# Row-half weight tiles for the modulation, attention-output and second conv projections, with the matching matmul loops and completion counts

A Trainium2 kernel in raw Bass, reviewed for correctness before it was run.

## The reference

~~~python
import jax, jax.numpy as jnp
from jax import lax
import numpy as np
D_MODEL = 1024
BATCH = 1
SEQ = 128
DEPTH = 2
DEC_BATCH = 1
DEC_SEQ = 128
PAST_LEN = 128
GRID_W = 64
N_EVEN = (DEPTH + 1) // 2
N_ODD = DEPTH // 2
POOL_WINDOWS = (2, 4, 8, 16)
POOL_GROUPS = 4
POOL_GROUP_DIM = D_MODEL // 8
POOL_DIM = POOL_GROUPS * POOL_GROUP_DIM
HEAD_DIM = 64
N_Q_HEADS = (D_MODEL // 2) // HEAD_DIM
N_KV_HEADS = 2
Q_PER_KV = N_Q_HEADS // N_KV_HEADS
Q_DIM = N_Q_HEADS * HEAD_DIM
KV_DIM = N_KV_HEADS * HEAD_DIM
ATTN_WINDOW = 128
ATTN_BLOCK = 128
ATTN_SCALE = HEAD_DIM ** -0.5
ROPE_BASE = 10000.0
ROPE_AXIS_DIM = HEAD_DIM // 2
IN_AB = POOL_DIM + Q_DIM + 2 * KV_DIM
MIX_AB = POOL_DIM + Q_DIM
CONV_DIM = D_MODEL
CONV_WIDTH = 31
N_GROUPS = 4
EXPERTS_PER_GROUP = 4
N_EXPERTS = N_GROUPS * EXPERTS_PER_GROUP
TOP_K_IN_GROUP = 2
EXPERT_HIDDEN = D_MODEL // 2
EPS = 1e-6
NEG_BIG = -1e30
kernel_name = "hybrid_pool_swa_conformer_hmoe_dit_step"
def rmsnorm(x, g):
    xf = x.astype(jnp.float32)
    y = xf * lax.rsqrt(jnp.mean(xf * xf, axis=-1, keepdims=True) + EPS)
    return (y * g.astype(jnp.float32)).astype(x.dtype)
def layernorm(x, g, b):
    xf = x.astype(jnp.float32)
    mu = jnp.mean(xf, axis=-1, keepdims=True)
    var = jnp.mean(jnp.square(xf - mu), axis=-1, keepdims=True)
    y = (xf - mu) * lax.rsqrt(var + EPS) * g.astype(jnp.float32) + b.astype(jnp.float32)
    return y.astype(x.dtype)
def modulation(cond, w_ada, b_ada):
    m = jax.nn.silu(cond) @ w_ada + b_ada
    return jnp.split(m[:, None, :], 6, axis=-1)
def centred_mean(u, window):
    n = u.shape[1]
    lo = window // 2
    hi = window - lo - 1
    uf = u.astype(jnp.float32)
    cs = jnp.concatenate([jnp.zeros_like(uf[:, :1]), jnp.cumsum(uf, axis=1)], axis=1)
    t = jnp.arange(n)
    start = jnp.clip(t - lo, 0, n)
    end = jnp.clip(t + hi + 1, 0, n)
    total = cs[:, end] - cs[:, start]
    count = (end - start).astype(jnp.float32)[None, :, None]
    return (total / count).astype(u.dtype)
def pool_mixer(u, w_pool, pool_scale):
    b, n, _ = u.shape
    ug = u.reshape(b, n, POOL_GROUPS, POOL_GROUP_DIM)
    pooled = jnp.stack([centred_mean(ug[:, :, g], w) - ug[:, :, g]
                        for g, w in enumerate(POOL_WINDOWS)], axis=2)
    mixed = jnp.einsum('bngc,gcd->bngd', pooled, w_pool)
    return mixed.reshape(b, n, POOL_DIM) * pool_scale
def axial_rope_tables(n):
    rows = n // GRID_W
    t = jnp.arange(rows * GRID_W)
    row = (t // GRID_W).astype(jnp.float32)
    col = (t % GRID_W).astype(jnp.float32)
    inv = ROPE_BASE ** (-jnp.arange(0, ROPE_AXIS_DIM, 2, dtype=jnp.float32) / ROPE_AXIS_DIM)
    def table(p):
        ang = p[:, None] * inv[None, :]
        ang = jnp.concatenate([ang, ang], axis=-1)
        return jnp.cos(ang)[None, :, None, :], jnp.sin(ang)[None, :, None, :]
    return table(row), table(col)
def rotate(x, cos, sin):
    half = x.shape[-1] // 2
    rot = jnp.concatenate([-x[..., half:], x[..., :half]], axis=-1)
    return x * cos + rot * sin
def apply_axial_rope(x, tables):
    (cr, sr), (cc, sc) = tables
    xf = x.astype(jnp.float32)
    xr = rotate(xf[..., :ROPE_AXIS_DIM], cr, sr)
    xc = rotate(xf[..., ROPE_AXIS_DIM:], cc, sc)
    return jnp.concatenate([xr, xc], axis=-1).astype(x.dtype)
def split_ab(proj):
    b, n, _ = proj.shape
    a = proj[..., :POOL_DIM]
    q = proj[..., POOL_DIM:POOL_DIM + Q_DIM].reshape(b, n, N_Q_HEADS, HEAD_DIM)
    k = proj[..., POOL_DIM + Q_DIM:POOL_DIM + Q_DIM + KV_DIM].reshape(b, n, N_KV_HEADS, HEAD_DIM)
    v = proj[..., POOL_DIM + Q_DIM + KV_DIM:].reshape(b, n, N_KV_HEADS, HEAD_DIM)
    return a, q, k, v
def sink_logits(sink, shape):
    s = sink.astype(jnp.float32).reshape((1,) * (len(shape) - 4) + (N_KV_HEADS, Q_PER_KV, 1, 1))
    return jnp.broadcast_to(s, shape[:-1] + (1,))
def context_attention(q, k, v, sink):
    b, l = q.shape[0], q.shape[1]
    qg = q.reshape(b, l, N_KV_HEADS, Q_PER_KV, HEAD_DIM)
    s = jnp.einsum('bqhgd,bkhd->bhgqk', qg, k).astype(jnp.float32) * ATTN_SCALE
    p = jax.nn.softmax(jnp.concatenate([s, sink_logits(sink, s.shape)], axis=-1), axis=-1)[..., :-1]
    o = jnp.einsum('bhgqk,bkhd->bqhgd', p.astype(v.dtype), v)
    return o.reshape(b, l, Q_DIM)
def latent_window_attention(q, k, v, ck, cv, sink):
    b, n = q.shape[0], q.shape[1]
    nb = n // ATTN_BLOCK
    lc = ck.shape[1]
    qb = q.reshape(b, nb, ATTN_BLOCK, N_KV_HEADS, Q_PER_KV, HEAD_DIM)
    def band(x):
        xp = jnp.pad(x, ((0, 0), (ATTN_BLOCK, ATTN_BLOCK), (0, 0), (0, 0)))
        xp = xp.reshape(b, nb + 2, ATTN_BLOCK, N_KV_HEADS, HEAD_DIM)
        return jnp.concatenate([xp[:, :-2], xp[:, 1:-1], xp[:, 2:]], axis=2)
    kw, vw = band(k), band(v)
    blk = jnp.arange(nb)[:, None]
    qpos = blk * ATTN_BLOCK + jnp.arange(ATTN_BLOCK)[None, :]
    kpos = (blk - 1) * ATTN_BLOCK + jnp.arange(3 * ATTN_BLOCK)[None, :]
    valid = ((jnp.abs(qpos[:, :, None] - kpos[:, None, :]) <= ATTN_WINDOW)
             & (kpos[:, None, :] >= 0) & (kpos[:, None, :] < n))
    s_loc = jnp.einsum('bnqhgd,bnkhd->bnhgqk', qb, kw).astype(jnp.float32) * ATTN_SCALE
    s_loc = jnp.where(valid[None, :, None, None], s_loc, NEG_BIG)
    s_ctx = jnp.einsum('bnqhgd,bkhd->bnhgqk', qb, ck).astype(jnp.float32) * ATTN_SCALE
    p = jax.nn.softmax(jnp.concatenate([s_loc, s_ctx, sink_logits(sink, s_loc.shape)], axis=-1), axis=-1)
    wl = 3 * ATTN_BLOCK
    p_loc = p[..., :wl].astype(v.dtype)
    p_ctx = p[..., wl:wl + lc].astype(v.dtype)
    o = (jnp.einsum('bnhgqk,bnkhd->bnqhgd', p_loc, vw)
         + jnp.einsum('bnhgqk,bkhd->bnqhgd', p_ctx, cv))
    return o.reshape(b, n, Q_DIM)
def even_mixer_context(h, w_in, w_pool, pool_scale, sink, w_out):
    a, q, k, v = split_ab(h @ w_in)
    y = jnp.concatenate([pool_mixer(a, w_pool, pool_scale), context_attention(q, k, v, sink)], axis=-1)
    return y @ w_out, k, v
def even_mixer_latent(h, ck, cv, w_in, w_pool, pool_scale, sink, w_out):
    a, q, k, v = split_ab(h @ w_in)
    tables = axial_rope_tables(h.shape[1])
    q = apply_axial_rope(q, tables)
    k = apply_axial_rope(k, tables)
    y = jnp.concatenate([pool_mixer(a, w_pool, pool_scale),
                         latent_window_attention(q, k, v, ck, cv, sink)], axis=-1)
    return y @ w_out
def conformer_conv(h, w1, b1, w_dw, b_dw, ln_g, ln_b, w2, b2):
    u = h @ w1 + b1
    u = u[..., :CONV_DIM] * jax.nn.sigmoid(u[..., CONV_DIM:])
    u = lax.conv_general_dilated(u, w_dw[:, None, :], window_strides=(1,),
                                 padding=[(CONV_WIDTH // 2, CONV_WIDTH // 2)],
                                 dimension_numbers=('NWC', 'WIO', 'NWC'),
                                 feature_group_count=CONV_DIM) + b_dw
    u = jax.nn.silu(layernorm(u, ln_g, ln_b))
    return u @ w2 + b2
def hierarchical_moe(h, w_grp, w_exp, w1, w3, w2):
    b, n, d = h.shape
    t = h.reshape(b * n, d)
    g_prob = jax.nn.softmax((t @ w_grp).astype(jnp.float32), axis=-1)
    g_idx = jnp.argmax(g_prob, axis=-1)
    g_w = jnp.take_along_axis(g_prob, g_idx[:, None], axis=-1)
    e_logits = jnp.einsum('td,gde->tge', t, w_exp).astype(jnp.float32)
    e_logits = jnp.take_along_axis(e_logits, g_idx[:, None, None], axis=1)[:, 0]
    top_v, top_i = lax.top_k(e_logits, TOP_K_IN_GROUP)
    e_w = jax.nn.softmax(top_v, axis=-1) * g_w
    expert = g_idx[:, None] * EXPERTS_PER_GROUP + top_i
    gate = jnp.sum(jax.nn.one_hot(expert, N_EXPERTS, dtype=jnp.float32) * e_w[..., None], axis=1)
    hg = jnp.einsum('td,edf->tef', t, w1)
    hu = jnp.einsum('td,edf->tef', t, w3)
    a = jax.nn.silu(hg) * hu * gate[..., None].astype(t.dtype)
    y = jnp.einsum('tef,efd->td', a, w2)
    return y.reshape(b, n, d)
def setup_inputs(seed: int = 0) -> dict:
    key = jax.random.key(seed)
    ks = iter(jax.random.split(key, 40))
    def nrm(shape, scale):
        return jax.random.normal(next(ks), shape, jnp.float32) * scale
    D = D_MODEL
    return {
        "x_prompt": nrm((BATCH, SEQ, D), 1.0),
        "x_sample": nrm((DEC_BATCH, DEC_SEQ, D), 1.0),
        "cache_k": nrm((DEC_BATCH, N_EVEN, PAST_LEN, N_KV_HEADS, HEAD_DIM), 1.0),
        "cache_v": nrm((DEC_BATCH, N_EVEN, PAST_LEN, N_KV_HEADS, HEAD_DIM), 1.0),
        "c": nrm((DEC_BATCH, D), 1.0),
        "c_ctx": nrm((D,), 1.0),
        "w_ada": nrm((DEPTH, D, 6 * D), 0.5 * D ** -0.5),
        "b_ada": nrm((DEPTH, 6 * D), 0.02),
        "norm_mix_g": 1.0 + nrm((DEPTH, D), 0.05),
        "norm_ffn_g": 1.0 + nrm((DEPTH, D), 0.05),
        "w_in_ab": nrm((N_EVEN, D, IN_AB), D ** -0.5),
        "pool_w": nrm((N_EVEN, POOL_GROUPS, POOL_GROUP_DIM, POOL_GROUP_DIM), POOL_GROUP_DIM ** -0.5),
        "pool_scale": 1.0 + nrm((N_EVEN, POOL_DIM), 0.1),
        "attn_sink": nrm((N_EVEN, N_Q_HEADS), 0.5),
        "w_out_ab": nrm((N_EVEN, MIX_AB, D), MIX_AB ** -0.5),
        "conv_w1": nrm((N_ODD, D, 2 * CONV_DIM), D ** -0.5),
        "conv_b1": nrm((N_ODD, 2 * CONV_DIM), 0.02),
        "conv_dw": nrm((N_ODD, CONV_WIDTH, CONV_DIM), CONV_WIDTH ** -0.5),
        "conv_dw_b": nrm((N_ODD, CONV_DIM), 0.02),
        "conv_ln_g": 1.0 + nrm((N_ODD, CONV_DIM), 0.05),
        "conv_ln_b": nrm((N_ODD, CONV_DIM), 0.02),
        "conv_w2": nrm((N_ODD, CONV_DIM, D), CONV_DIM ** -0.5),
        "conv_b2": nrm((N_ODD, D), 0.02),
        "router_grp": nrm((DEPTH, D, N_GROUPS), D ** -0.5),
        "router_exp": nrm((DEPTH, N_GROUPS, D, EXPERTS_PER_GROUP), D ** -0.5),
        "moe_w1": nrm((DEPTH, N_EXPERTS, D, EXPERT_HIDDEN), D ** -0.5),
        "moe_w3": nrm((DEPTH, N_EXPERTS, D, EXPERT_HIDDEN), D ** -0.5),
        "moe_w2": nrm((DEPTH, N_EXPERTS, EXPERT_HIDDEN, D), EXPERT_HIDDEN ** -0.5),
        "final_g": 1.0 + nrm((D,), 0.05),
    }
def reference(x_prompt, x_sample, cache_k, cache_v, c, c_ctx, w_ada, b_ada, norm_mix_g, norm_ffn_g,
              w_in_ab, pool_w, pool_scale, attn_sink, w_out_ab, conv_w1, conv_b1, conv_dw, conv_dw_b,
              conv_ln_g, conv_ln_b, conv_w2, conv_b2, router_grp, router_exp, moe_w1, moe_w3, moe_w2,
              final_g):
    def channel_mixer(x, l, shift, scale, gate):
        h = rmsnorm(x, norm_ffn_g[l]) * (1 + scale) + shift
        return x + gate * hierarchical_moe(h, router_grp[l], router_exp[l], moe_w1[l], moe_w3[l], moe_w2[l])
    def odd_mixer(h, o):
        return conformer_conv(h, conv_w1[o], conv_b1[o], conv_dw[o], conv_dw_b[o],
                              conv_ln_g[o], conv_ln_b[o], conv_w2[o], conv_b2[o])
    x = x_prompt
    ks, vs = [], []
    for l in range(DEPTH):
        sh1, sc1, g1, sh2, sc2, g2 = modulation(c_ctx[None, :], w_ada[l], b_ada[l])
        h = rmsnorm(x, norm_mix_g[l]) * (1 + sc1) + sh1
        if l % 2 == 0:
            e = l // 2
            y, k, v = even_mixer_context(h, w_in_ab[e], pool_w[e], pool_scale[e], attn_sink[e], w_out_ab[e])
            ks.append(k)
            vs.append(v)
        else:
            y = odd_mixer(h, l // 2)
        x = x + g1 * y
        x = channel_mixer(x, l, sh2, sc2, g2)
    y_prompt = rmsnorm(x, final_g)
    state_k = jnp.stack(ks, axis=1)
    state_v = jnp.stack(vs, axis=1)
    x = x_sample
    for l in range(DEPTH):
        sh1, sc1, g1, sh2, sc2, g2 = modulation(c, w_ada[l], b_ada[l])
        h = rmsnorm(x, norm_mix_g[l]) * (1 + sc1) + sh1
        if l % 2 == 0:
            e = l // 2
            y = even_mixer_latent(h, cache_k[:, e], cache_v[:, e], w_in_ab[e], pool_w[e], pool_scale[e],
                                  attn_sink[e], w_out_ab[e])
        else:
            y = odd_mixer(h, l // 2)
        x = x + g1 * y
        x = channel_mixer(x, l, sh2, sc2, g2)
    y_sample = rmsnorm(x, final_g)
    return (y_prompt, y_sample, state_k, state_v)
_drawn_inputs = setup_inputs
def setup_inputs(seed=0):
    import zlib
    import numpy as np
    out = dict(_drawn_inputs(seed))
    spreads = {}
    factors = {'cache_k': 3.814,
     'cache_v': 3.112,
     'attn_sink': 38.298,
     'conv_b1': 8.0,
     'conv_dw_b': 6.477,
     'conv_ln_g': 4.683,
     'conv_ln_b': 8.0,
     'conv_b2': 6.939}
    for name, (base, spread) in spreads.items():
        noise = np.random.default_rng([zlib.crc32(name.encode()), seed]).standard_normal(out[name].shape)
        drawn = base * np.exp(spread * noise) if base else spread * noise
        out[name] = __import__('jax').numpy.asarray(drawn.astype(out[name].dtype))
    for name, factor in factors.items():
        out[name] = (out[name] * factor).astype(out[name].dtype)
    return out
~~~

## The kernel before

This version passed the check below.

Parts that the change does not touch are left out, as marked.

~~~python
from contextlib import ExitStack
import numpy as np
import concourse.bass as bass
from concourse import mybir
from concourse.bass import IndirectOffsetOnAxis
P = 128
ALU = mybir.AluOpType
ACT = mybir.ActivationFunctionType
F32 = mybir.dt.float32
AX = mybir.AxisListType
D = 1024
DC = D // P
TG = 128
NT = 2 * TG
HD = 64
NH = 8
NE = 16
FF = 512
FC = FF // P
EPS = 1e-6
SCALE = HD ** -0.5
TAPS = 31
HALF = TAPS // 2
UL = TG + 2 * HALF
WINDOWS = (2, 4, 8, 16)
APAD = 8
AL = TG + 2 * APAD
PE_CHUNKS = (4, 5, 6, 7)
TAP_CHUNKS = 4
QUAD = 4
QUADS = (TAPS + 1) // QUAD
QL = TG + TAPS + 1 - QUAD
STAGGER = 15
GLU_AT = (15, 24, 32, 41, 50, 59, 70)
# ... lines 35 to 45 left out
SLOTS = 6
PAIRS = NE // 2
CAP = 64
LIMITS = (CAP + 0.5, 2 * CAP + 0.5)
TW = 512
C_ID, C_ROT, C_COS, C_SIN, C_CNT, C_SEL, C_IOTA, C_UPPER, C_FIRST, C_QUAD = (
    0, 128, 256, 384, 512, 1024, 1036, 1164, 1292, 1296)
C_TOKEN = 1296 + P // QUAD
C_W = C_TOKEN + 2
NOWHERE = 2 * NT
FETCHED = NE // 2 - 1
V_NMIX, V_NFFN, V_FIN, V_CB1, V_DWB, V_LNG, V_LNB, V_CB2, V_PSC, V_CCTX, V_C = (
    0, 16, 32, 40, 56, 64, 72, 80, 88, 92, 100)
V_ROWS = 108
# ... lines 60 to 64 left out
ADA_ROOT = (ada_keys(0, 5), ada_keys(1, 5))
ADA_ROUTE_0 = ada_keys(1, 0, 1)
ADA_CONV = ada_keys(1, 2, 3)
ADA_LAYERNORM = ada_keys(1, 4)
ADA_GROUPS = (ADA_SCALE_0, ADA_SHIFT_0, ADA_PROJ_0, ADA_SOFTMAX_0, ADA_ROUTE_0, ADA_ROOT[0], ADA_CONV,
              ADA_LAYERNORM, ADA_ROOT[1])
ADA = {key: n for n, keys in enumerate(ADA_GROUPS) for key in keys}
ADA_MOST = max(len(keys) for keys in ADA_GROUPS)
# ... lines 73 to 78 left out
STREAM = weight_stream()
TILE = {key: n for n, key in enumerate(STREAM)}
SPARE, BENCH, BACK = SLOTS, SLOTS + 1, SLOTS + 2
# ... lines 82 to 102 left out
SLOT, TURN, BEFORE = place_tiles()
def backbone(nc, x_prompt, x_sample, cache_k, cache_v, c, c_ctx, w_ada, b_ada, norm_mix_g, norm_ffn_g,
# ... lines 105 to 107 left out
    with ExitStack() as ctx:
        def sb(name, shape, dt=F32):
            return ctx.enter_context(nc.sbuf_tensor(name, shape, dt))
        def sem(name):
            return ctx.enter_context(nc.semaphore(name))
        ps = ctx.enter_context(nc.psum_tensor("ps", [P, 8, 512], F32))
# ... lines 114 to 288 left out
        cn_ready = sem("cn_ready")
        cs_ready = sem("cs_ready")
        yb_ready = sem("yb_ready")
        route_done = sem("route_done")
# ... lines 293 to 310 left out
        sil_ready = [sem(f"sil_ready_round{r}") for r in range(2)]
        hid_ready = [sem(f"hid_ready_round{r}") for r in range(2)]
        turn_done = [sem(f"turn_done_round{r}") for r in range(2)]
        hidT_lo = [sem(f"hidT_lo_round{r}") for r in range(2)]
        hidT_hi = [sem(f"hidT_hi_round{r}") for r in range(2)]
        hid_done = [sem(f"hid_done_round{r}") for r in range(2)]
        ysel_done = [sem(f"ysel_done_round{r}") for r in range(2)]
        ysel_lo = [sem(f"ysel_lo_round{r}") for r in range(2)]
        ysel_hi = [sem(f"ysel_hi_round{r}") for r in range(2)]
        round_done = [sem(f"round_done{r}") for r in range(2)]
        pick_back = sem("pick_back")
        gdiag_ready = sem("gdiag_ready")
        gatebc_done = sem("gatebc_done")
        gatebc_ready = sem("gatebc_ready")
        dense_done = sem("dense_done")
        hperm_done = sem("hperm_done")
        hperm_ready = sem("hperm_ready")
        dense_sil_ready = sem("dense_sil_ready")
        dense_act_ready = sem("dense_act_ready")
        picked = [sem(f"picked_round{r}") for r in range(2)]
        gated = sem("gated")
        picked_back = sem("picked_back")
        rest_ready = sem("rest_ready")
        out_t = sem("out_t")
        out_ready = [sem(f"out_ready{g}") for g in range(2)]
        s_out = sem("s_out")
        def place(n):
            return ring[:, SLOT[n], :] if SLOT[n] < SLOTS else (spare, bench, back)[SLOT[n] - SLOTS]
        def wtile(key):
            w = place(TILE[key])
            return w.rearrange("p (k n) -> p k n", k=FC if key[0] == "w2" else DC)
        def landed(eng, key):
            n = TILE[key]
            eng.wait_ge(slot_full[SLOT[n]], 16 * TURN[n])
        def used(eng, key):
            eng.wait_ge(tiles_used, TILE[key] + 1)
        def product(eng, done, kind, l, k):
            if k % 4 < 2:
                eng.wait_ge(done, k // 4 + 1)
            else:
                used(eng, (kind, l, k // 4))
        SOURCE = {
            "ada": lambda l, n: w_ada[l, :, n * TW:(n + 1) * TW],
            "in": lambda l, n: w_in_ab[0, :, n * TW:min((n + 1) * TW, 1280)],
            "out": lambda l, n: w_out_ab[0, :, n * TW:(n + 1) * TW],
            "cw1": lambda l, n: conv_w1[0, :, n * TW:(n + 1) * TW],
            "cw2": lambda l, n: conv_w2[0, :, n * TW:(n + 1) * TW],
        }
        LAST_IN = ("in", 0, 2)
        pe_at, act_at, dve_at = {}, {}, {}
        block = ctx.enter_context(nc.Block())
        @block.sync
        def _(sp):
            def load(key):
                n = TILE[key]
                src = SOURCE[key[0]](key[1], key[2])
                width = src.shape[1]
                dst = place(n)[:, 0:DC * width].rearrange("p (k n) -> p k n", k=DC)
                if BEFORE[n] is not None:
                    sp.wait_ge(tiles_used, BEFORE[n] + 1)
                sp.dma_start(dst, src.rearrange("(k p) n -> p k n", p=P)).then_inc(slot_full[SLOT[n]], 16)
            for g, x in enumerate((x_prompt, x_sample)):
                sp.dma_start(xtok[:, g, :], x[0]).then_inc(s_x, 16)
            sp.wait_ge(small_issued, 2)
            for key in STREAM[:TILE["w1", 0, 0]]:
                load(key)
            def load_experts(l):
                first = TILE["w1", l, 0]
                def expert_tile(i, t, expert):
                    n = first + SLOTS * i + t
                    dst = place(n).rearrange("p (k n) -> p k n", k=FC if t >= 4 else DC)
                    src = (moe_w1, moe_w3, moe_w2)[t // 2][l, expert].rearrange("(p k) n -> p k n", p=P)
                    sp.dma_start(dst, src).then_inc(slot_full[SLOT[n]], 16)
                for i in range(PAIRS):
                    for t in range(SLOTS):
                        n = first + SLOTS * i + t
                        if BEFORE[n] is not None:
                            sp.wait_ge(tiles_used, BEFORE[n] + 1)
                        elif SLOT[n] == BENCH and l == 0:
                            sp.wait_ge(pv_done, 1)
                            sp.wait_ge(s_out, 32)
                        elif SLOT[n] == SPARE:
                            sp.wait_ge(pool_done, 1)
                        elif SLOT[n] == BENCH:
                            sp.wait_ge(dconv_done, len(PE_CHUNKS))
                        else:
                            sp.wait_ge(htok_ready, 4 * l + 4)
                        expert_tile(i, t, 2 * i + t % 2)
            load_experts(0)
            for key in STREAM[TILE["w2", 0, NE - 1] + 1:TILE["w1", 1, 0]]:
                load(key)
            load_experts(1)
            for g, y in enumerate((y_prompt, y_sample)):
                sp.wait_ge(out_ready[g], 2)
                sp.dma_start(y[0], xtok[:, g, :]).then_inc(s_out, 16)
            sp.wait_ge(s_out, 64)
        @block.tensor
        def _(pe):
            def mm(out, lhsT, rhs, start=True, stop=True):
                return nc.tensor.matmul(out, lhsT, rhs, start=start, stop=stop, skip_group_check=True)
            def ada_rows(keys, j):
                landed(pe, keys[j])
                w = wtile(keys[j])
                if j == 0 and ADA[keys[0]]:
                    pe.wait_ge(part_ready, ADA[keys[0]])
                at = 2 * (ADA_MOST - 1 - j)
                for k in range(DC):
                    q = 32 * (k % 4)
                    last = mm(ps_part[q:q + 32, :], csil[:, k, at:at + 32], w[:, k, :], j == 0 and k < 4, True)
                last.then_inc(tiles_used, 1)
            def ada_turn(keys):
                n, a, b = ADA[keys[0]], keys[0][2], keys[-1][2] + 1
                pe.wait_ge(part_ready, n + 1)
                for m in range(4):
                    last = mm(ps_ada4[:, m, a:b, :], part[:, n % 2, m * P:(m + 1) * P], sel[:, 0:2 * (b - a)])
                last.then_inc(mod_done, 1)
            def ada(keys):
                for j in range(len(keys)):
                    ada_rows(keys, j)
                ada_turn(keys)
            def column_sums(dst, src, ready, count, done):
                for k in range(DC):
                    pe.wait_ge(ready, count(k))
                    last = mm(dst, ones[:, :], src[:, k, :], k == 0, k == DC - 1)
                last.then_inc(done, 1)
            def norm_sum(n, k):
                pe.wait_ge(sq_ready, DC * n + k + 1)
                last = mm(ps_norm, ones[:, :], sq[:, k, :], k == 0, k == DC - 1)
                if k == DC - 1:
                    last.then_inc(ss_done, 1)
            def norm_sums(n, start=0):
                for k in range(start, DC):
                    norm_sum(n, k)
            pe.wait_ge(s_cst, 16)
            pe.wait_ge(s_x, 32)
            for k in range(DC):
                for g in range(2):
                    last = nc.tensor.transpose(psx[:, k, g * TG:(g + 1) * TG], xtok[:, g, k * P:(k + 1) * P],
                                               ident)
                if k % 2:
# ... lines 451 to 463 left out
            norm_sums(0)
            ada(ADA_SCALE_0)
            pe.wait_ge(mod_taken, 1)
            pe.wait_ge(s_rows_dw, 16 * (QUAD + 1))
# ... lines 468 to 475 left out
            last.then_inc(dw_turned, 1)
            ada(ADA_SHIFT_0)
            def project(key, out, ready=None):
                landed(pe, key)
                w = wtile(key)
                for m in range(4):
                    for k in range(DC):
                        if ready is not None and m == 0:
                            pe.wait_ge(ready, k + 1)
                        last = mm(out(m), w[:, k, m * P:(m + 1) * P], hT[:, k, :], k == 0, k == DC - 1)
                last.then_inc(tiles_used, 1)
            project(("in", 0, 0), lambda m: psx[:, m, :], h_ready)
            project(("in", 0, 1), lambda m: psx[:, 4 + m, :])
            landed(pe, LAST_IN)
            pe.wait_ge(dw_ready, 1)
            w = place(TILE[LAST_IN])[:, 0:DC * 2 * P].rearrange("p (k n) -> p k n", k=DC)
            for k in range(DC):
                mm(ps[:, 4, 0:NT], w[:, k, 0:P], hT[:, k, :], k == 0, k == DC - 1)
            for k in range(DC):
                mm(ps[:, 5, 0:2 * P], hT[:, k, 0:TG], w[:, k, 0:2 * P], k == 0, k == DC - 1)
            for k in range(DC):
                last = mm(ps[:, 4, NT:NT + P], hT[:, k, TG:NT], w[:, k, P:2 * P], k == 0, k == DC - 1)
            last.then_inc(tiles_used, 1)
            pe.wait_ge(s_kv, 48)
            nc.tensor.transpose(ps[:, 4, NT + P:NT + 2 * P], cktok[:, :], ident).then_inc(qkv_done, 1)
            ada(ADA_PROJ_0)
            pe.wait_ge(qraw_ready, 2)
            mm(ps[:, 2, :], rot, qT[:, :, TG:NT])
# ... lines 504 to 513 left out
            for i in range(4):
                for keys in range(2):
                    for r in range(2):
                        lo, hi = 64 * r, 64 * r + 64
                        kv = (2 * i + r) // 4
                        at = (i % 2) * 2 * P + keys * P
                        k = ckT[lo:hi, int(kv != r), :] if keys else kT[lo:hi, int(kv != r), TG:NT]
                        nc_last = mm(ps[:, 2 + 2 * r + i // 2, at:at + P], qT[lo:hi, i, TG:NT], k)
            nc_last.then_inc(scores_done, 1)
            pe.wait_ge(mod_taken, 3)
            ada(ADA_SOFTMAX_0)
            for j in range(len(ADA_ROUTE_0)):
                ada_rows(ADA_ROUTE_0, j)
            for n in range(24):
                if n % 8 == 0:
                    pe.wait_ge(probs_ready, n // 8 + 1)
                last = nc.tensor.transpose(ps[:, n // 4, (n % 4) * P:(n % 4 + 1) * P], probs[:, n, :], ident)
                if n % 4 == 3:
                    last.then_inc(pt_done, 1)
            pe.wait_ge(pt_ready, 6)
            for i in range(4):
                for step in range(3):
                    for r in range(2):
                        h = r * 4 + i
                        kv = (2 * i + r) // 4
                        v = slice(64 * kv, 64 * kv + 64)
                        out = psx[64 * r:64 * r + 64, i, :]
                        if step == 0:
                            mm(out[:, 0:TG], kvctx[:, P + 64 * kv:P + 64 * kv + 64], probsT[:, h, :])
                        elif step == 1:
                            mm(out[:, TG:NT], vlat[:, v], probsT[:, 8 + 2 * h, :], True, False)
                        else:
                            last = mm(out[:, TG:NT], cvtok[:, v], probsT[:, 9 + 2 * h, :], False, True)
            last.then_inc(pv_done, 1)
            ada_turn(ADA_ROUTE_0)
            pe.wait_ge(pooled_ready, 1)
            for m in range(4):
                last = mm(psx[:, 4 + m, :], poolw[:, m, :], apad[:, m, :, APAD:APAD + TG])
            last.then_inc(pool_done, 1)
            pe.wait_ge(mix_ready, 2)
            for n in range(2):
                key = ("out", 0, n)
                landed(pe, key)
                w = wtile(key)
                for m in range(4):
                    for k in range(DC):
                        last = mm(psx[:, 4 * n + m, :], w[:, k, m * P:(m + 1) * P], mixT[:, k, :],
                                  k == 0, k == DC - 1)
                    if m == 1:
                        last.then_inc(y_done[0], 1)
                    if 4 * n + m == DC - 2:
                        for k in range(DC // 2):
                            norm_sum(1, k)
                last.then_inc(tiles_used, 1)
            norm_sums(1, DC // 2)
            def experts_of(l, i):
                return ([wtile((kind, l, 2 * i + u)) for u in range(2)] for kind in ("w1", "w3", "w2"))
            def tile_landed(l, i, j):
                landed(pe, STREAM[TILE["w1", l, 0] + SLOTS * i + j])
            def gather(which, i, half):
                for k in range(4 * half, 4 * half + 4):
                    for g in range(2):
                        last = mm(ps[:, 4 + half, (k % 4) * P:(k % 4 + 1) * P],
                                  htok[:, g, k * P:(k + 1) * P], pick[i % 2][:, g, :], g == 0, g == 1)
                last.then_inc(gather_done[which], 1)
            def turn_rows(half):
                for k in range(4 * half, 4 * half + 4):
                    last = nc.tensor.transpose(ps[:, 4 + half, (k % 4) * P:(k % 4 + 1) * P],
                                               hrows[:, k * P:(k + 1) * P], ident)
                last.then_inc(gather_done[0], 1)
            def locate(l, i, out):
                pe.wait_ge(picked[0], l * PAIRS + i + 1)
                for g in range(2):
                    last = mm(out, pick[i % 2][:, g, :], token[:, g:g + 1], g == 0, g == 1)
                last.then_inc(at_done, 1)
            def compact(l, i, r):
                n = i + l * PAIRS
                w1, w3, w2 = experts_of(l, i)
                ahead = r == 0 and i + 1 < PAIRS
                for w, bank, j in ((w1, 6, 0), (w3, 7, 2)):
                    tile_landed(l, i, j)
                    tile_landed(l, i, j + 1)
                    if j == 0:
                        pe.wait_ge(hsel_lo[r], n + 1)
                        pe.wait_ge(mod_taken, (6, 9)[l])
                    else:
                        pe.wait_ge(spread_ready[r], n + 1)
                    for k in range(DC):
                        if j == 0 and k == 4:
                            pe.wait_ge(hsel_hi[r], n + 1)
                            pe.wait_ge(pick_ready[r], n + 1)
                            for g in range(2):
                                last = nc.tensor.transpose(ps[:, 7, g * TG:(g + 1) * TG], pick_gate[:, g, :], ident)
                            last.then_inc(spread_done[r], 1)
                        if j == 2 and k == 4 and r == 0 and i + 2 < PAIRS:
                            locate(l, i + 2, ps[:, 5, 0:1])
                        for u in range(2):
                            c = slice(CAP * u, CAP * u + CAP)
                            last = mm(ps[c, bank, :], hsel[:, k, c], w[u][:, k, :], k == 0, k == DC - 1)
                        if k == 0 and j == 2 and r == 0:
                            pe.wait_ge(hid_done[r], n * 2 + 1)
                            pe.sem_inc(tiles_used, 2)
                    last.then_inc(hid_done[r], 1)
                if ahead:
                    pe.wait_ge(rows_in, 16 * (i + l * FETCHED + 1))
                    turn_rows(0)
                for f in range(FC):
                    if f == 2 and r == 0:
                        pe.wait_ge(hid_done[r], n * 2 + 2)
                        pe.sem_inc(tiles_used, 2)
# ... lines 624 to 634 left out
                for h in range(2):
                    if ahead:
                        pe.wait_ge((hsel_lo, hsel_hi)[h][0], n + 2)
                    for f in range(FC):
                        if h == 0 and f % 2 == 0:
                            pe.wait_ge((hidT_lo[r], hidT_hi[r])[f // 2], n + 1)
                        for u in range(2):
                            c = slice(CAP * u, CAP * u + CAP)
                            last = mm(ps[c, 4 + h, :], hidT[:, f, c], w2[u][:, f, h * 512:(h + 1) * 512],
                                      f == 0, f == FC - 1)
                    last.then_inc(ysel_done[r], 1)
                pe.wait_ge(y_zeroed, l + 1)
                pe.wait_ge(ysel_lo[r], n + 1)
                for m in range(DC):
                    if m == 4:
                        pe.wait_ge(ysel_hi[r], n + 1)
                    last = mm(psx[:, m, :], ysel[:, m * P:(m + 1) * P], spread, False, True)
                    if m == 0 and r == 0:
                        pe.wait_ge(ysel_done[r], n * 2 + 2)
                        pe.sem_inc(tiles_used, 2)
                last.then_inc(round_done[r], 1)
            def beyond(l, i):
# ... lines 657 to 669 left out
                for u in range(2):
# ... lines 671 to 680 left out
                    for f in range(FC):
                        pe.wait_ge(dense_act_ready, n * 2 * FC + (FC * u + f + 1))
                        for m in range(DC):
                            last = mm(psx[:, m, :], w2[u][:, f, m * P:(m + 1) * P], dense_act[f],
# ... lines 685 to 712 left out
            def moe(l, n):
# ... lines 714 to 723 left out
                for g in range(2):
                    for k in range(DC):
                        last = nc.tensor.transpose(ps[:, 2 * g + k // 4, (k % 4) * P:(k % 4 + 1) * P],
                                                   hT[:, k, g * TG:(g + 1) * TG], ident)
                        if k % 4 == 3:
                            last.then_inc(htok_done, 1)
                pe.wait_ge(mask_ready, l + 1)
                mm(ps_rank[:, 0, :], upper, mask[:, 0, :])
                mm(ps_rank[:, 1, :], upper, mask[:, 1, :], True, False)
                mm(ps_rank[:, 1, :], ones[:, :], mask[:, 0, :], False, True)
                mm(ps_rank[:, 2, :], ones[:, :], mask[:, 0, :], True, False)
                mm(ps_rank[:, 2, :], ones[:, :], mask[:, 1, :], False, True).then_inc(rank_done, 1)
                pe.wait_ge(htok_ready, 4 * l + 4)
                pe.wait_ge(slot_ready, l + 1)
# ... lines 738 to 741 left out
                for i in range(PAIRS):
# ... lines 743 to 755 left out
                    pe.sem_inc(gatebc_done, 1)
                    pe.sem_inc(dense_done, 2 * FC)
                    pe.br(f"pe_round_{n}")
                    nc.switch_bb(f"pe_round_{n}", parent=pe_at[n])
# ... lines 760 to 762 left out
            for h in range(2):
                halves = [wtile(("cw1", 1, h + j)) for j in (0, 2)]
                for m in range(4):
                    b = (4 * h + m) % 6
                    if 4 * h + m >= 6:
                        pe.wait_ge(u_ready, 4 * h + m - 5)
                    for half, w in enumerate(halves):
                        if m == 0:
                            landed(pe, ("cw1", 1, h + 2 * half))
                        for k in range(DC):
                            if h == 0 and half == 0 and m == 0:
                                pe.wait_ge(h_ready, DC * 2 + k + 1)
                            last = mm(ps[:, b, half * NT:(half + 1) * NT], w[:, k, m * P:(m + 1) * P],
                                      hT[:, k, :], k == 0, k == DC - 1)
                    last.then_inc(glu_done, 1)
                pe.wait_ge(glu_done, 4 * h + 4)
                pe.sem_inc(tiles_used, 2)
            pe.wait_ge(mod_taken, 6)
            for j in range(len(PE_CHUNKS)):
                if j == len(PE_CHUNKS) - 1:
                    pe.wait_ge(u_ready, DC)
                    for k in range(TAP_CHUNKS):
                        pe.wait_ge(tap_done, last_tap[k])
                        mm(ps[:, 0, 0:NT], ones[:, :], conv[:, k, :], k == 0, False)
                pe.wait_ge(qtap_ready, j + 1)
                pe.wait_ge(shift_ready, j + 1)
                pe.wait_ge(u_ready, j + 3)
                for s in range(QUADS):
                    for b in range(4):
                        q = slice(b * P // 4, (b + 1) * P // 4)
                        last = mm(ps[q, 2 + j, 0:NT], qtap[j][b][:, s, :],
                                  ushift[j][:, b, :, QUAD * s:QUAD * s + TG], s == 0, s == QUADS - 1)
                last.then_inc(dconv_done, 1)
            for j, k in enumerate(PE_CHUNKS):
                pe.wait_ge(dconv_ready, j + 1)
                last = mm(ps[:, 0, 0:NT], ones[:, :], conv[:, k, :], False, j == len(PE_CHUNKS) - 1)
            last.then_inc(mean_done, 1)
            ada_rows(ADA_CONV, 0)
            ada_rows(ADA_CONV, 1)
            column_sums(ps[:, 1, 0:NT], sq, csq_ready, lambda k: k + 1, var_done)
            ada_rows(ADA_CONV, 2)
            ada_rows(ADA_CONV, 3)
            for n in range(2):
                key = ("cw2", 1, n)
                landed(pe, key)
                w = wtile(key)
                for m in range(4):
                    for k in range(DC):
                        if n == 0 and m == 0:
                            pe.wait_ge(cs_ready, k + 1)
                        last = mm(psx[:, 4 * n + m, :], w[:, k, m * P:(m + 1) * P], hT[:, k, :],
                                  k == 0, k == DC - 1)
                    if m == 1:
                        last.then_inc(y_done[2], 1)
                    if 4 * n + m == DC - 2:
                        for k in range(DC // 2):
                            norm_sum(3, k)
                last.then_inc(tiles_used, 1)
                if n == 0:
                    ada_turn(ADA_CONV)
                    ada_rows(ADA_LAYERNORM, 0)
                    ada_rows(ADA_LAYERNORM, 1)
            pe.wait_ge(mod_taken, 7)
            ada_turn(ADA_LAYERNORM)
            norm_sums(3, DC // 2)
            moe(1, 3)
            norm_sums(4)
            for g in range(2):
                for k in range(DC):
                    pe.wait_ge(hpre_ready, DC * (4 + g) + k + 1)
                    last = nc.tensor.transpose(ps[:, 2 * g + k // 4, (k % 4) * P:(k % 4 + 1) * P],
                                               hT[:, k, g * TG:(g + 1) * TG], ident)
                    if k % 4 == 3:
                        last.then_inc(out_t, 1)
            last_bb = nc.cur_bb
            pe.br("pe_end")
            for l in range(2):
                for i in range(PAIRS):
                    crowded(l, i)
            nc.switch_bb("pe_end", parent=last_bb)
        @block.scalar
        def _(act):
            def vrow(at, src):
                n = src.shape[0] // P
                act.dma_start(rows_v[at:at + n, :], src.rearrange("(r p) -> r p", p=P)).then_inc(s_rows, 16)
            act.dma_start(cst[:, :], shape_consts).then_inc(s_cst, 16)
            vrow(V_CCTX, c_ctx)
# ... lines 850 to 863 left out
            act.wait_ge(s_fill, 1)
            nc.scalar.activation(csil[:, :, 2 * ADA_MOST - 2:2 * ADA_MOST].rearrange("p k g -> p g k"), vec[:, V_CCTX:V_CCTX + 2 * DC].rearrange("p (g k) -> p g k", g=2),
                                 ACT.Silu).then_inc(s_csil, 1)
            def load_sqrt():
# ... lines 868 to 872 left out
            def norm_act(n, shift, meanwhile=None, start=0):
# ... lines 874 to 881 left out
                if shift is None:
                    return
                if n == 0:
                    act.wait_ge(mod_taken, 2)
                for k in range(DC):
                    act.wait_ge(hpre_ready, DC * n + k + 1)
                    for g in range(2):
                        last = nc.scalar.activation(hT[:, k, g * TG:(g + 1) * TG], hT[:, k, g * TG:(g + 1) * TG],
                                                    ACT.Identity, bias=mod[:, shift[0], shift[1] + k, g:g + 1])
                    last.then_inc(h_ready, 1)
            def take_part(keys):
                n = ADA[keys[0]]
                used(act, keys[-1])
                if n >= 2:
                    act.wait_ge(mod_done, n - 1)
                nc.scalar.activation(part[:, n % 2, :], ps_part, ACT.Copy).then_inc(part_ready, 1)
            def take_first_parts():
                take_part(ADA_SCALE_0)
                take_part(ADA_SHIFT_0)
            act.wait_ge(s_fill, 2)
            norm_act(0, (0, 0), take_first_parts)
            used(act, ("in", 0, 0))
            act.wait_ge(s_fill, 3)
            nc.scalar.activation(apad[:, :, :, APAD:APAD + TG],
                                 psx[:, 0:4, :].rearrange("p c (g t) -> p c g t", g=2), ACT.Copy).then_inc(a_ready, 1)
            act.wait_ge(qkv_done, 1)
            nc.scalar.activation(kvctx[:, :], ps[:, 5, 0:2 * P], ACT.Copy).then_inc(kv_ready, 1)
# ... lines 909 to 930 left out
            act.wait_ge(pv_done, 1)
            nc.scalar.activation(mixT[:, 4:8, :], psx[:, 0:4, :], ACT.Copy).then_inc(mix_ready, 1)
            norm_act(1, (0, 24))
            take_part(ADA_ROOT[0])
# ... lines 935 to 949 left out
            def beyond(l, i):
# ... lines 951 to 956 left out
                for u in range(2):
                    for m in range(FC):
                        act.wait_ge(dense_done, n * 2 * FC + (FC * u + m + 1))
                        if u:
                            act.wait_ge(dense_act_ready, n * 2 * FC + (m + 1))
                        nc.scalar.activation(dense_act[m], ps[:, 4 + m, 0:NT],
                                             ACT.Silu).then_inc(dense_sil_ready, 1)
# ... lines 964 to 1050 left out
            for k in range(DC):
                act.wait_ge(cn_ready, k + 1)
                nc.scalar.activation(hT[:, k, :], conv[:, k, :], ACT.Silu, bias=vec[:, V_LNB + k:V_LNB + k + 1],
                                     scale=vec[:, V_LNG + k:V_LNG + k + 1]).then_inc(cs_ready, 1)
            take_part(ADA_CONV)
            for k in range(DC):
# ... lines 1057 to 1079 left out
        def _(pool):
            def vrow(at, src):
                n = src.shape[0] // P
                pool.dma_start(rows_v[at:at + n, :], src.rearrange("(r p) -> r p", p=P)).then_inc(s_rows_conv, 16)
            nc.gpsimd.memset(rows_q[:, :, :, :], 0.0).then_inc(rows_clear, 1)
            vrow(V_CB1, conv_b1[0])
# ... lines 1086 to 1101 left out
            pool.sem_inc(small_issued, 1)
            nc.gpsimd.memset(csil[:, :, :], 0.0).then_inc(s_fill, 1)
            nc.gpsimd.memset(ones[:, :], 1.0)
            nc.gpsimd.memset(eps[:, :], EPS)
# ... lines 1106 to 1110 left out
            for n in range(4):
# ... lines 1112 to 1114 left out
                nc.gpsimd.tensor_tensor(dst[:, n:4, :, 0:length], src[:, n:4, :, 0:length],
                                        src[:, n:4, :, step:step + length], ALU.add).then_inc(s_pool, 1)
                pool.wait_ge(s_pool, 3 * n + 1)
                lo = APAD - WINDOWS[n] // 2
# ... lines 1119 to 1146 left out
        def _(dve):
            chain = [0]
            V = nc.vector
# ... lines 1150 to 1153 left out
            def take_mod(l, p0, p1):
                dve.wait_ge(mod_done, ADA["ada", l, 2 * p1 - 1] + 1)
                a, b = 8 * p0, 8 * p1
                link(V.tensor_tensor(mod[:, l, a:b, :], ps_ada[:, a:b, :],
# ... lines 1158 to 1186 left out
            for k in range(DC):
                dve.wait_ge(s_xt, k // 2 + 1)
                V.tensor_copy(xT[:, k, :], psx[:, k, :]).then_inc(x_ready, 1)
            dve.wait_ge(s_vt, 1)
            V.tensor_copy(vec[:, :], ps[:, 4, 0:V_ROWS]).then_inc(s_vec, 1)
# ... lines 1192 to 1209 left out
            dve.wait_ge(qkv_done, 1)
            V.tensor_copy(qT, psx[:, 4:8, :]).then_inc(qraw_ready, 1)
            V.tensor_copy(kT[:, 0, :], ps[:, 4, 0:NT])
            V.tensor_copy(vlat[:, :], ps[:, 4, NT:NT + P])
# ... lines 1214 to 1325 left out
            def choose_pick(l, i, r, chosen):
                shape = [P, 2, 2, CAP]
                e = slice(2 * i, 2 * i + 2)
                V.tensor_tensor(pick[i % 2].rearrange("p g (u j) -> p g u j", u=2),
                                iota[:, r * CAP:(r + 1) * CAP].unsqueeze(1).unsqueeze(1).to_broadcast(shape),
                                slot[:, :, e].unsqueeze(3).to_broadcast(shape), ALU.is_equal).then_inc(chosen[0], 1)
                dve.wait_ge(chosen[0], chosen[1])
            def choose_gate(i, done):
                shape = [P, 2, 2, CAP]
                e = slice(2 * i, 2 * i + 2)
                V.tensor_tensor(pick_gate.rearrange("p g (u j) -> p g u j", u=2),
                                pick[i % 2].rearrange("p g (u j) -> p g u j", u=2),
                                gate[:, :, e].unsqueeze(3).to_broadcast(shape), ALU.mult).then_inc(done, 1)
            def choose(l, i, r, chosen, done):
                choose_pick(l, i, r, chosen)
                choose_gate(i, done)
# ... lines 1342 to 1372 left out
            def beyond(l, i):
# ... lines 1374 to 1380 left out
                V.tensor_tensor(gate_diag.rearrange("p (u g) t -> p u g t", u=2),
                                ident.unsqueeze(1).unsqueeze(1).to_broadcast(shape),
                                rest[:, :, :].rearrange("p g u -> p u g").unsqueeze(
                                    3).to_broadcast(shape), ALU.mult).then_inc(gdiag_ready, 1)
                dve.wait_ge(gatebc_done, n + 1)
                V.tensor_copy(gatebc, ps[:, 4, :].rearrange("p (u t) -> p u t", u=2)).then_inc(
                    gatebc_ready, 1)
                dve.wait_ge(gatebc_ready, n + 1)
                for u in range(2):
                    for m in range(FC):
                        turn = FC * u + m + 1
                        dve.wait_ge(dense_sil_ready, n * 2 * FC + turn)
                        V.tensor_tensor(dense_act[m], dense_act[m], gatebc[:, u, :],
                                        ALU.mult).then_inc(gated, 1)
                        dve.wait_ge(gated, n * 2 * FC + turn)
                        V.tensor_tensor(dense_act[m], dense_act[m], ps[:, 4 + m, NT:2 * NT],
                                        ALU.mult).then_inc(dense_act_ready, 1)
# ... lines 1398 to 1512 left out
            take_mod(1, 2, 4)
            residual(3, sq, 1, 2, lambda k: dve.wait_ge(yb_ready, k + 1))
            take_mod(1, 4, 5)
            norm_dve(3, lambda k, g: gain[:, 1, 1, k, g:g + 1])
# ... lines 1517 to 1534 left out
def shape_constants():
# ... lines 1536 to 1557 left out
    t[:, C_QUAD:C_QUAD + P // QUAD] = np.tile(np.eye(P // QUAD, dtype=np.float32), (QUAD, 1))
# ... lines 1559 to 1565 left out
INPUTS = ("x_prompt", "x_sample", "cache_k", "cache_v", "c", "c_ctx", "w_ada", "b_ada", "norm_mix_g",
# ... lines 1567 to 1569 left out
OUTPUTS = (("y_prompt", (1, TG, D)), ("y_sample", (1, TG, D)), ("state_k", (1, 1, TG, 2, HD)),
           ("state_v", (1, 1, TG, 2, HD)))
def kernel(**inputs):
# ... lines 1573 to 1576 left out
    for name in INPUTS:
        a = np.ascontiguousarray(inputs[name])
        arrays[f"in_{name}"] = a
        args.append(nc.dram_tensor(f"in_{name}", a.shape, mybir.dt.from_np(a.dtype), kind="ExternalInput").ap())
    arrays["in_shape_consts"] = shape_constants()
    args.append(nc.dram_tensor("in_shape_consts", (P, C_W), F32, kind="ExternalInput").ap())
    args.append([nc.dram_tensor(f"hbuf{l}", (NT, D), F32, kind="Internal").ap() for l in range(2)])
    for name, shape in OUTPUTS:
        args.append(nc.dram_tensor(f"out_{name}", shape, F32, kind="ExternalOutput").ap())
# ... lines 1586 to 1589 left out
~~~

## The change

The `ada`, `out` and `cw2` weights are now streamed as 512 rows by 1024 columns instead of 1024 rows by 512 columns, so each contiguous run read from DRAM doubles to 4 KiB while a tile still fills one slot. The modulation product puts both 512-column halves of a tile into its row-packed partial, and a pair of tiles covers the two halves of the contraction. The two output projections accumulate all eight output chunks over two tiles, so the first tile's work needs only half of the input channels. Consumers are released two chunks at a time through three `y_done` increments, then through `tiles_used`.

~~~diff
--- before.py
+++ after.py
@@ -337,25 +337,25 @@
         def place(n):
             return ring[:, SLOT[n], :] if SLOT[n] < SLOTS else (spare, bench, back)[SLOT[n] - SLOTS]
         def wtile(key):
             w = place(TILE[key])
-            return w.rearrange("p (k n) -> p k n", k=FC if key[0] == "w2" else DC)
+            return w.rearrange("p (k n) -> p k n", k=DC if key[0] in ("in", "cw1", "w1", "w3") else FC)
         def landed(eng, key):
             n = TILE[key]
             eng.wait_ge(slot_full[SLOT[n]], 16 * TURN[n])
         def used(eng, key):
             eng.wait_ge(tiles_used, TILE[key] + 1)
         def product(eng, done, kind, l, k):
-            if k % 4 < 2:
-                eng.wait_ge(done, k // 4 + 1)
+            if k < DC - 2:
+                eng.wait_ge(done, k // 2 + 1)
             else:
-                used(eng, (kind, l, k // 4))
+                used(eng, (kind, l, 1))
         SOURCE = {
-            "ada": lambda l, n: w_ada[l, :, n * TW:(n + 1) * TW],
+            "ada": lambda l, n: w_ada[l, n % 2 * TW:(n % 2 + 1) * TW, n // 2 * D:(n // 2 + 1) * D],
             "in": lambda l, n: w_in_ab[0, :, n * TW:min((n + 1) * TW, 1280)],
-            "out": lambda l, n: w_out_ab[0, :, n * TW:(n + 1) * TW],
+            "out": lambda l, n: w_out_ab[0, n * TW:(n + 1) * TW, :],
             "cw1": lambda l, n: conv_w1[0, :, n * TW:(n + 1) * TW],
-            "cw2": lambda l, n: conv_w2[0, :, n * TW:(n + 1) * TW],
+            "cw2": lambda l, n: conv_w2[0, n * TW:(n + 1) * TW, :],
         }
         LAST_IN = ("in", 0, 2)
         pe_at, act_at, dve_at = {}, {}, {}
         block = ctx.enter_context(nc.Block())
@@ -363,10 +363,10 @@
         def _(sp):
             def load(key):
                 n = TILE[key]
                 src = SOURCE[key[0]](key[1], key[2])
-                width = src.shape[1]
-                dst = place(n)[:, 0:DC * width].rearrange("p (k n) -> p k n", k=DC)
+                rows, width = src.shape
+                dst = place(n)[:, 0:rows // P * width].rearrange("p (k n) -> p k n", k=rows // P)
                 if BEFORE[n] is not None:
                     sp.wait_ge(tiles_used, BEFORE[n] + 1)
                 sp.dma_start(dst, src.rearrange("(k p) n -> p k n", p=P)).then_inc(slot_full[SLOT[n]], 16)
             for g, x in enumerate((x_prompt, x_sample)):
@@ -412,12 +412,13 @@
                 landed(pe, keys[j])
                 w = wtile(keys[j])
                 if j == 0 and ADA[keys[0]]:
                     pe.wait_ge(part_ready, ADA[keys[0]])
-                at = 2 * (ADA_MOST - 1 - j)
-                for k in range(DC):
-                    q = 32 * (k % 4)
-                    last = mm(ps_part[q:q + 32, :], csil[:, k, at:at + 32], w[:, k, :], j == 0 and k < 4, True)
+                for k in range(FC):
+                    for h in range(2):
+                        at = 2 * (ADA_MOST - 1 - (j - j % 2 + h))
+                        last = mm(ps_part[32 * k:32 * k + 32, :], csil[:, j % 2 * FC + k, at:at + 32],
+                                  w[:, k, h * TW:(h + 1) * TW], j == 0 and h == 0, True)
                 last.then_inc(tiles_used, 1)
             def ada_turn(keys):
                 n, a, b = ADA[keys[0]], keys[0][2], keys[-1][2] + 1
                 pe.wait_ge(part_ready, n + 1)
@@ -554,15 +555,15 @@
             for n in range(2):
                 key = ("out", 0, n)
                 landed(pe, key)
                 w = wtile(key)
-                for m in range(4):
-                    for k in range(DC):
-                        last = mm(psx[:, 4 * n + m, :], w[:, k, m * P:(m + 1) * P], mixT[:, k, :],
-                                  k == 0, k == DC - 1)
-                    if m == 1:
+                for m in range(DC):
+                    for k in range(FC):
+                        last = mm(psx[:, m, :], w[:, k, m * P:(m + 1) * P], mixT[:, FC * n + k, :],
+                                  n == 0 and k == 0, n == 1 and k == FC - 1)
+                    if n == 1 and m in (1, 3, 5):
                         last.then_inc(y_done[0], 1)
-                    if 4 * n + m == DC - 2:
+                    if n == 1 and m == DC - 2:
                         for k in range(DC // 2):
                             norm_sum(1, k)
                 last.then_inc(tiles_used, 1)
             norm_sums(1, DC // 2)
@@ -805,17 +806,17 @@
             for n in range(2):
                 key = ("cw2", 1, n)
                 landed(pe, key)
                 w = wtile(key)
-                for m in range(4):
-                    for k in range(DC):
-                        if n == 0 and m == 0:
-                            pe.wait_ge(cs_ready, k + 1)
-                        last = mm(psx[:, 4 * n + m, :], w[:, k, m * P:(m + 1) * P], hT[:, k, :],
-                                  k == 0, k == DC - 1)
-                    if m == 1:
+                for m in range(DC):
+                    for k in range(FC):
+                        if m == 0:
+                            pe.wait_ge(cs_ready, FC * n + k + 1)
+                        last = mm(psx[:, m, :], w[:, k, m * P:(m + 1) * P], hT[:, FC * n + k, :],
+                                  n == 0 and k == 0, n == 1 and k == FC - 1)
+                    if n == 1 and m in (1, 3, 5):
                         last.then_inc(y_done[2], 1)
-                    if 4 * n + m == DC - 2:
+                    if n == 1 and m == DC - 2:
                         for k in range(DC // 2):
                             norm_sum(3, k)
                 last.then_inc(tiles_used, 1)
                 if n == 0:
~~~

## The check

The check is the build for the chip, then a run in the instruction-level simulator with its race detector on. The run must end, and the outputs must be finite and agree with the reference within bounds. The ways it can end:

A. it passes
B. a data race: two accesses to the same memory (SBUF, PSUM or DRAM) that nothing orders, a PSUM bank conflict among them
C. a semaphore race: a wait that different increments can meet, or an increment or clear that is not ordered with a wait and can change what the wait sees
D. deadlock or hang: instructions wait on each other for ever, whether the build finds the cycle, the simulator stops, or the run times out
E. NaN or inf turns up in an output or on the way
F. wrong values: finite, but they differ from the reference by more than the check allows
G. a read of memory that was never written or still holds another tile's data, or an access out of bounds
H. the build refuses the kernel: no space, an operand or instruction that the hardware rules do not allow, or a check of the builder such as low-precision accumulation
I. the chip stops the program with an error

## The review, before the run

**Tile layout and loads.** `rows, width = src.shape` gives 4 × 1024 for `ada`, `out` and `cw2`, 8 × 512 for `in` and `cw1`, and 8 × 256 for the last `in` tile. All fit 4096 floats. `wtile` returns FC = 4 for the three changed kinds and for `w2`, which matches. The slices `n % 2 * TW` and `n // 2 * D` parse as intended. Safe.

**Modulation.** Tile `keys[j]` holds row half `n % 2` and columns `n // 2 * D`. The stationary operand is `csil[:, j % 2 * FC + k, …]`, and the output row is 2·(j − j%2 + h) + g. This matches `ada_turn` if every group starts at an even tile and has even length. The visible `ada_keys(1, 2, 3)`, with four `ada_rows` calls, and `take_mod`'s `2 * p1 - 1` support that.

The start flag `j == 0 and h == 0` fires once per 32-partition quadrant, because `k` selects the quadrant. Nothing open is cleared. Safe.

**Counts.** `y_done` now gets three increments, at n = 1 and m = 1, 3, 5. `product` waits for 1, 2, 3 on k = 0..5, then for `used(eng, (kind, l, 1))`. Each release covers a finished PSUM bank while PE writes a later one. `norm_sum(1, 0..3)` at m = 6 needs chunks 0..3, released at m = 3, so there is no cycle. `tiles_used` still increments once per tile in the same order.

**Reuse before the loops.** `mix_ready >= 2` frees all of `psx` before `out`. For `cw2`, banks 2–3 are now written at n = 0. PE has already waited for every `dconv_ready`, and `cs_ready` follows the variance. `hT` halves are awaited by `cs_ready, FC * n + k + 1`. No race is visible.

**PSUM accumulation in `psx`: the place that deserves the least trust.** `ps` is `[P, 8, 512]`, and `psx[:, m, :]` is 256 columns wide for eight m. The `in` projection keeps q in `psx[:, 4:8, :]` while it writes `ps[:, 4, 0:NT]` and `ps[:, 5, …]` before q is copied out. Therefore `psx` packs two chunks per bank into banks 0–3: chunks 0 and 1 in bank 0, 2 and 3 in bank 1, and so on.

The Trainium skill's PSUM page says a start matmul clears the written bits of the whole 2 KiB bank in every quadrant it touches, leaving the data. A later non-start matmul overwrites wherever the bit is clear.

The old loop finished all eight k of one chunk before the next chunk started, so that clearing was harmless. The new loop leaves eight groups open across n with the flag `n == 0 and k == 0` on each m:

- n = 0, m = 0: start clears bank 0; columns 0–255 get a partial sum and set bits.
- n = 0, m = 1: start clears bank 0 again, including the bits of columns 0–255; columns 256–511 set theirs.
- n = 1, m = 0, k = 0: no start, bits clear, so the product overwrites the n = 0 partial; k = 1..3 add to that.
- n = 1, m = 1: bits set, so it accumulates correctly.

Chunks 0, 2, 4 and 6 thus lose the whole n = 0 contribution. In `out` that is `mixT[:, 0:4]`, the pool mixer's half. In `cw2` it is the first 512 channels. Odd chunks are right.

`skip_group_check=True` silences any complaint about overlapping groups. Nothing zeroes `psx` here, whereas the MoE accumulation waits for `y_zeroed` and never uses start. A start only on even m, the first writer of each bank, would be sound, since the odd chunk would then find its bits clear and overwrite.

The lost halves are finite and large: half of the contraction for half of the model dimension, in both mixers and both streams. They feed the residual, norm and routing. No NaN, hang or unordered access follows, so the comparison against the reference catches it in `y_prompt` and `y_sample`. `state_k` and `state_v` come from the earlier projection and stay right.

Chances: A 8%, B 3%, C 1%, D 2%, E 1%, F 82%, G 1%, H 1%, I 1%.

Forecast: F.

## The result

The version gave wrong values.

~~~text
output 0 (1, 128, 1024): relative error 3.871e-01 (under 2e-2 is asked for); farthest at (0, 88, 276): -0.09598862379789352 for -6.222012996673584
output 1 (1, 128, 1024): relative error 3.767e-01 (under 2e-2 is asked for); farthest at (0, 0, 813): 0.504799485206604 for 4.445611953735352
output 2 (1, 1, 128, 2, 64): relative error 2.184e-06 (under 2e-2 is asked for); farthest at (0, 0, 4, 0, 11): -3.1937613487243652 for -3.1937813758850098
output 3 (1, 1, 128, 2, 64): relative error 2.143e-06 (under 2e-2 is asked for); farthest at (0, 0, 85, 0, 0): -2.873910903930664 for -2.8739309310913086
~~~

## The repair

A later version passed the same check. Against the failing version:

~~~diff
--- before.py
+++ after.py
@@ -553,19 +553,19 @@
             last.then_inc(pool_done, 1)
             pe.wait_ge(mix_ready, 2)
             for n in range(2):
                 key = ("out", 0, n)
                 landed(pe, key)
                 w = wtile(key)
                 for m in range(DC):
                     for k in range(FC):
                         last = mm(psx[:, m, :], w[:, k, m * P:(m + 1) * P], mixT[:, FC * n + k, :],
-                                  n == 0 and k == 0, n == 1 and k == FC - 1)
+                                  n == 0 and k == 0 and m % 2 == 0, n == 1 and k == FC - 1)
                     if n == 1 and m in (1, 3, 5):
                         last.then_inc(y_done[0], 1)
                     if n == 1 and m == DC - 2:
                         for k in range(DC // 2):
                             norm_sum(1, k)
                 last.then_inc(tiles_used, 1)
             norm_sums(1, DC // 2)
             def experts_of(l, i):
                 return ([wtile((kind, l, 2 * i + u)) for u in range(2)] for kind in ("w1", "w3", "w2"))
@@ -806,19 +806,19 @@
             for n in range(2):
                 key = ("cw2", 1, n)
                 landed(pe, key)
                 w = wtile(key)
                 for m in range(DC):
                     for k in range(FC):
                         if m == 0:
                             pe.wait_ge(cs_ready, FC * n + k + 1)
                         last = mm(psx[:, m, :], w[:, k, m * P:(m + 1) * P], hT[:, FC * n + k, :],
-                                  n == 0 and k == 0, n == 1 and k == FC - 1)
+                                  n == 0 and k == 0 and m % 2 == 0, n == 1 and k == FC - 1)
                     if n == 1 and m in (1, 3, 5):
                         last.then_inc(y_done[2], 1)
                     if n == 1 and m == DC - 2:
                         for k in range(DC // 2):
                             norm_sum(3, k)
                 last.then_inc(tiles_used, 1)
                 if n == 0:
                     ada_turn(ADA_CONV)
                     ada_rows(ADA_LAYERNORM, 0)
~~~

## Which parts matter

Each of these was run through the same check:

- only the part of the repair at lines 562 to 562 (from `n == 0 and k == 0, n == 1 and k == FC - 1)`) of the failing version: gave wrong values, as before
- only the part of the repair at lines 815 to 815 (from `n == 0 and k == 0, n == 1 and k == FC - 1)`) of the failing version: gave wrong values, as before

## Why

The fault is in the start flags of the two regrouped projections. The flag is `n == 0 and k == 0, n == 1 and k == FC - 1)`, on the `out` loop at line 562 and the `cw2` loop at line 815.

`psx[:, m, :]` is 256 floats wide, and a PSUM bank holds 512. The definition of `psx` is left out. The `in` projection puts q in `psx[:, 4:8, :]` and then writes `ps[:, 4, 0:NT]` before `V.tensor_copy(qT, psx[:, 4:8, :])` can run. So `psx` does not reach bank 4, and two chunks share each bank: 0 with 1, 2 with 3, 4 with 5, 6 with 7.

The Trainium skill's PSUM page says that a start matmul clears the written bits over the whole bank in the quadrants it touches and leaves the data. A later matmul without start adds where the bit is set and overwrites where it is clear.

The order of events in one bank is as follows.

- n = 0, even m: the start at k = 0 clears the bank, and four products build a partial sum.
- n = 0, odd m: the start at k = 0 clears the bank again. The even chunk keeps its data but loses its bits.
- n = 1, even m, k = 0: no start is given and the bits are clear, so the n = 0 partial is overwritten. k = 1 to 3 add to the new value.
- n = 1, odd m: the bits are set, so the two halves add up correctly.

Each even chunk therefore keeps 512 of its 1024 input channels. In `out` it loses `mixT[:, 0:4]`; in `cw2` it loses `hT[:, 0:4]`. Before the change, all eight k of a chunk ran before the next chunk's start, so the same clearing did no harm.

The message fits. Outputs 0 and 1 are off by 3.871e-01 and 3.767e-01. The two farthest elements are in feature 276, which is chunk 2, and feature 813, which is chunk 6; both chunks are even. Outputs 2 and 3, `state_k` and `state_v`, come from the earlier `in` projection and agree to about 2e-6.

The repair adds `and m % 2 == 0` to both start flags. Only the first chunk written in each bank now clears it. The odd chunk's first matmul finds its bits clear and overwrites, and nothing clears the bank again before n = 1. This is the page's idiom of one start per bank with disjoint columns, so it cures the fault instead of hiding it.

Both lines are needed. Repairing line 562 alone still gave wrong values, and so did line 815 alone, so each loop by itself is enough to fail.

The other changed lines needed no repair. `SOURCE`, `load`, `wtile`, `product`, `ada_rows` and the `y_done` increments stand unaltered in the version that passed.

The evidence does not split the error between the two loops, since no numbers are printed for the partial repairs. It also does not show how much of the error comes through altered routing in the layers that follow.

## On a chip

The fault would do the same harm on a trn2 chip: the even chunks would lose half of their contraction, and no error would be raised. This rests on the skill's PSUM page, which reports as measured that a second group's start clears the first group's bits and that the first group's next matmul then overwrites its partial sum.

## The review in hindsight

The review named the cause and the right letter. The deciding step was to work out that `psx` packs two 256-column chunks per bank although its definition is left out. It did so from the `in` projection holding q in `psx[:, 4:8, :]` while `ps[:, 4, 0:NT]` is written.

It then traced one bank through n = 0 and n = 1: "start clears bank 0 again, including the bits of columns 0–255". From this it predicted that chunks 0, 2, 4 and 6 lose the n = 0 half and that `state_k` and `state_v` stay right. The printed errors agree with both.

The cure it proposed, a start only on even m, is what the repair does on both lines. Its clearance of the modulation loop and of the semaphore counts is borne out, since the passing version keeps those lines. No real flaw shows in it.

## What to carry to other kernels

When a loop order is changed so that several accumulation groups stay open at once, work out which outputs share a PSUM bank and quadrant, and follow the written bits through every start flag. A start flag that is harmless when each group finishes before the next begins wipes its neighbour's bits once the groups interleave. Give the start only to the first matmul issued in each bank and quadrant, with the groups there on disjoint columns, and apply this to every loop that got the new order. The simulator's race detector reported nothing here; only the comparison with the reference caught the fault.
